# A change to a kernel

A Trainium2 kernel in raw Bass. Each change is traced through the code before it is run; then its result is given, and at the end why.

## The inputs

From the reference program:

~~~python
D_MODEL = 1024
BATCH = 1
SEQ = 1024
DEPTH = 1
DEC_BATCH = 8
DEC_SEQ = 8
PAST_LEN = 8192
PAGE_SIZE = 128
N_META = 16
H_R = 8
HD_R = 64
C_R = H_R * HD_R
D_W_LORA = 64
D_A_LORA = 64
D_G_LORA = 128
P_R = 3 * C_R + D_W_LORA + D_A_LORA + D_G_LORA
LNX_EPS = 64e-5
H_A = 8
H_KV = 4
HD_A = 64
C_A = H_A * HD_A
C_KV = H_KV * HD_A
H_IDX = 8
D_IDX = 64
TOPK_MAX = 256
P_A = C_A + 2 * C_KV + H_IDX * D_IDX + H_IDX + D_IDX
ROPE_THETA = 500000.0
ROT_FRAC = 4
Q_BLOCK = 128
P_G = 2 * D_MODEL
N_IN = P_R + P_A + P_G
D_FF = ((8 * D_MODEL // 3 + 127) // 128) * 128
CONV_W = 3
RMS_EPS = 1e-6
kernel_name = 'hybrid_rwkv7_dsa_step'
~~~

The reference program's inputs, by name, type and shape:

~~~text
x_prompt: float32 [1, 1024, 1024]
x_sample: float32 [8, 8, 1024]
cache_k: float32 [1, 640, 128, 4, 64]
cache_v: float32 [1, 640, 128, 4, 64]
cache_kidx: float32 [1, 640, 128, 64]
state_rwkv: float32 [1, 8, 8, 64, 64]
state_rwkv_shift: float32 [1, 8, 1792]
state_ffn_conv: float32 [1, 8, 2, 2816]
page_table: int32 [8, 64]
meta_tokens: float32 [16, 1024]
norm1_g: float32 [1, 1024]
w_in: float32 [1, 1024, 5448]
rwkv_mu: float32 [1, 1792]
rwkv_w0: float32 [1, 512]
rwkv_w_w2: float32 [1, 64, 512]
rwkv_a0: float32 [1, 512]
rwkv_w_a2: float32 [1, 64, 512]
rwkv_w_g2: float32 [1, 128, 512]
rwkv_k_k: float32 [1, 512]
rwkv_k_a: float32 [1, 512]
rwkv_r_k: float32 [1, 8, 64]
rwkv_lnx_g: float32 [1, 512]
rwkv_lnx_b: float32 [1, 512]
w_br_rwkv: float32 [1, 512, 1024]
w_br_attn: float32 [1, 512, 1024]
w_out: float32 [1, 1024, 1024]
norm2_g: float32 [1, 1024]
w_up: float32 [1, 1024, 5632]
conv_w: float32 [1, 3, 2816]
conv_b: float32 [1, 2816]
w_down: float32 [1, 2816, 1024]
final_norm_g: float32 [1024]
~~~

## The kernel

This version passes the check below. Parts that the changes do not touch are left out, as marked.

~~~python
import concourse.bass as bass
from concourse import mybir
from contextlib import ExitStack
F32 = mybir.dt.float32
I32 = mybir.dt.int32
U32 = mybir.dt.uint32
ALU = mybir.AluOpType
ACT = mybir.ActivationFunctionType
AX = mybir.AxisListType
D = 1024
KD = D // 128
N_META, SEQ = 16, 1024
TP = N_META + SEQ
# ... lines 14 to 27 left out
def project_attention(nc, I, xT, ident, T, k_out, v_out, ki_out, S):
# ... lines 29 to 31 left out
    with ExitStack() as sc:
        sc.enter_context(nc.cleanup_on_exit())
        W = sc.enter_context(nc.sbuf_tensor("pa_W", [128, 4, KD, NC4], F32))
# ... lines 35 to 46 left out
        PG = sc.enter_context(nc.psum_tensor("pa_PG", [128, 4, 512], F32))
        PT = sc.enter_context(nc.psum_tensor("pa_PT", [128, 12, 128], F32))
        PR = sc.enter_context(nc.psum_tensor("pa_PR", [128, 512], F32))
        written, loaded, w_in, x_in = (
            [nc.alloc_semaphore(name=f"pa_{n}{i}") for i in range(k)]
            for n, k in (("written", 2), ("loaded", 3), ("w_in", 5), ("x_in", 3)))
        (g_in, ident_in, cs_in, gained, summed, rooted, gemm_done, copied, roped, turned, stored, spread,
         levelled) = (
            nc.alloc_semaphore(name=f"pa_{n}")
# ... lines 56 to 230 left out
CH = 64
COLS = [(0, 368), (368, 368), (736, 368)]
def prompt_and_project(nc, I, S, E, T, xT, KX, kx_in, ya_out, ya_dram, PM_dram, shift_out, gates, ident):
# ... lines 234 to 241 left out
    with ExitStack() as sc:
        sc.enter_context(nc.cleanup_on_exit())
        def sb(name, shape, dt=F32):
            return sc.enter_context(nc.sbuf_tensor(f"dp_{name}", shape, dt))
# ... lines 246 to 251 left out
        P = sb("P", [128, 4, TP])
# ... lines 253 to 259 left out
        W = sb("W", [128, 2, KD, 256])
# ... lines 261 to 268 left out
        names = ("small_in", "later_in", "dotted", "rectified", "weighted", "scored", "peaked", "expd", "normed", "tiled",
                 "untiled", "summed", "placed", "zeroed", "padded", "turned",
                 "gathered", "masked", "spread", "early_in", "indexed", "product", "copied", "mixed", "sent", "packed", "same_in",
                 "tallied", "totalled")
        (small_in, later_in, dotted, rectified, weighted, scored, peaked, expd, normed, tiled, untiled, summed, placed,
         zeroed, padded, turned, gathered, masked, spread, early_in, indexed, product, copied, mixed, sent, packed,
         same_in, tallied, totalled) = (nc.alloc_semaphore(name=f"dp_{n}") for n in names)
        w_in, gate_out, pm_out, spilled = (
            [nc.alloc_semaphore(name=f"dp_{n}{i}") for i in range(2)]
# ... lines 278 to 280 left out
        HEADS = [(0, None)] + [(j, h) for j in range(1, NQ) for h in range(8)]
# ... lines 282 to 307 left out
        with nc.Block() as block:
            @block.sync
            def _(sp):
# ... lines 311 to 314 left out
                def sends(u):
# ... lines 316 to 321 left out
                    if j == 2 and t < NT:
                        sp.wait_ge(mixed, t + 1)
                        sp.dma_start(PM_dram[t], PMT[:, t % 2]).then_inc(pm_out[t % 2], 16)
                        if t == NT - 1:
                            sp.dma_start(shift_out, SH[:, :, :]).then_inc(sent, 16)
# ... lines 327 to 334 left out
                sp.dma_start(mu[:, :], I["mu"]).then_inc(small_in, 16)
                sp.dma_start(sh[:, :, :], I["shift"]).then_inc(small_in, 16)
# ... lines 337 to 361 left out
                sp.wait_ge(sent, 16)
# ... lines 363 to 502 left out
            def _(act):
# ... lines 504 to 569 left out
                act.wait_ge(zeroed, 1)
                act.wait_ge(small_in, 32)
# ... lines 572 to 594 left out
            def _(pool):
                for i in range(2):
                    pool.memset(PX[:, i, 0:1], 0.0)
                pool.drain().then_inc(zeroed, 1)
# ... lines 599 to 779 left out
def sample_scores(nc, I, E, low, KX, SCT, kx_in, ya_out, sent, PM_dram, SC, ident):
    NR = 4 * 4
    with ExitStack() as sc:
        sc.enter_context(nc.cleanup_on_exit())
        def sb(name, shape, dt=F32):
            return sc.enter_context(nc.sbuf_tensor(f"ss_{name}", shape, dt))
# ... lines 786 to 794 left out
        PW = sc.enter_context(nc.psum_tensor("ss_PW", [128, 2, 512], F32))
        names = ("woven", "turned", "evacuated", "dotted", "rectified", "weighted", "placed", "ready",
                 "own_dotted", "own_rectified", "own_weighted", "own_placed", "own_sent", "low_in")
        (woven, turned, evacuated, dotted, rectified, weighted, placed, ready,
         own_dotted, own_rectified, own_weighted, own_placed, own_sent,
         low_in) = (nc.alloc_semaphore(name=f"ss_{n}") for n in names)
        with nc.Block() as block:
            @block.sync
            def _(sp):
# ... lines 804 to 813 left out
                for p in range(4):
                    sp.wait_ge(placed, 4 * p + 4)
                    for t in range(4):
                        rows = SCT[32 * t:32 * t + 16, p % 2].rearrange("p r n -> p (r n)")
                        early, late = SC[16 * p:16 * p + 16, :], SC[64 + 16 * p:64 + 16 * p + 16, :]
                        if t < 2:
                            sp.dma_start(early[:, 2048 * t:2048 * t + 2048], rows).then_inc(sent[p % 2], 16)
                        elif t == 2:
                            sp.dma_start(early[:, 4096:HALF], rows[:, 0:HALF - 4096]).then_inc(sent[p % 2], 16)
                            sp.dma_start(late[:, 0:6144 - HALF], rows[:, HALF - 4096:]).then_inc(sent[p % 2], 16)
                        else:
                            sp.dma_start(late[:, 6144 - HALF:PAST - HALF], rows).then_inc(sent[p % 2], 16)
# ... lines 826 to 918 left out
            def _(dve):
# ... lines 920 to 925 left out
                def place(r):
                    dve.wait_ge(weighted, r + 1)
                    if r % 4 == 0 and r >= 8:
                        dve.wait_ge(sent[r // 4 % 2], 80)
                    dve.tensor_copy(SCT[:, r // 4 % 2, r % 4, :], PW[:, r % 2, :]).then_inc(placed, 1)
# ... lines 931 to 938 left out
                dve.tensor_copy(SCQ[:, :], PW[:, 0, 0:QS]).then_inc(own_placed, 1)
# ... lines 940 to 948 left out
def rwkv_factors(nc, I, PM_dram, PM, low, F, PL, pats, pats_in, sc_sent):
# ... lines 950 to 955 left out
    with ExitStack() as sc:
        sc.enter_context(nc.cleanup_on_exit())
        def sb(name, shape, dt=F32):
            return sc.enter_context(nc.sbuf_tensor(f"rf_{name}", shape, dt))
# ... lines 960 to 967 left out
        W0, W1, A0, A1, G0, G1, PC = (
            sc.enter_context(nc.psum_tensor(f"rf_P{i}", [128, 512], F32)) for i in range(7))
        PW, PA, PG = (W0, W1), (A0, A1), (G0, G1)
# ... lines 971 to 974 left out
        (small_in, keep_in, hsum_in, k_in, r_in, v_in, squared, sq_done, bounded, rooted, inverted, w_done, a_done,
         g_done, back_done, bonus_done, w_read, a_read, g_read, summed, mapped, normed, bonused, exps,
         bonus_read) = (nc.alloc_semaphore(name=f"rf_{n}") for n in names)
        at = lambda u: (u // 4, u % 4, slice(PARTS[u // 4][0], sum(PARTS[u // 4])), PARTS[u // 4][1])
        with nc.Block() as block:
            @block.sync
            def _(sp):
# ... lines 982 to 986 left out
                for dst, src in ((hback[:, :, :], I["hback32"]), (g2[:, :], I["w_g2"]), (ones[:, :], I["ones_pair"])):
                    sp.dma_start(dst, src).then_inc(small_in, 16)
# ... lines 989 to 993 left out
            def _(pe):
# ... lines 995 to 1001 left out
                def square_sums():
                    pe.wait_ge(hsum_in, 16)
                    for c in range(4):
                        pe.wait_ge(squared, c + 1)
# ... lines 1006 to 1020 left out
                pe.wait_ge(small_in, 16 * 3)
# ... lines 1022 to 1039 left out
            def _(act):
# ... lines 1041 to 1044 left out
                for u in range(NV):
                    j, c, cols, w = at(u)
                    if u == BEFORE:
                        act.wait_ge(k_in, 16)
                        for e in range(4):
                            act.activation(SQ[:, e], PM[:, 4 + e, :], ACT.Square,
                                           scale=vec[:, 2, e:e + 1]).then_inc(squared, 1)
# ... lines 1052 to 1063 left out
                for u in range(NV):
# ... lines 1065 to 1072 left out
                    act.activation(F["G"][:, c, cols], PG[u % 2][:, 0:w], ACT.Copy).then_inc(g_read, 1)
# ... lines 1074 to 1138 left out
def rwkv_chunks(nc, I, PM, F, PL, pats, pats_in, M, soon, s_out, ss_out, yr_dram, ya_dram, SC_dram, gates, ident):
    with ExitStack() as sc:
        sc.enter_context(nc.cleanup_on_exit())
        def sb(name, shape, dt=F32):
            return sc.enter_context(nc.sbuf_tensor(f"rc_{name}", shape, dt))
# ... lines 1144 to 1151 left out
        US = sb("US", [128, 4, CH])
        ST = sb("ST", [128, 4, CH])
        SS = sb("SS", [128, 4, NSEQ, CH])
        big, big2 = (sb(n, [128, NSEQ, CH]) for n in ("big", "big2"))
        var = sb("var", [8, 2, 256])
        SQ = sb("SQ", [128, 4, 256])
        LV = sc.enter_context(nc.psum_tensor("rc_LV", [128, 2, 2, 512], F32))
        G0, G1, C0, C1 = (sc.enter_context(nc.psum_tensor(f"rc_P{i}", [128, 512], F32)) for i in range(4))
        square_of = lambda s: LV[:, s, :, 0:2 * CH].rearrange("p b (e n) -> p b e n", e=2)
        turned_of = lambda s: LV[:, s, :, 2 * CH:4 * CH].rearrange("p b (e n) -> p b e n", e=2)
        in_banks = lambda t: t.rearrange("p (b e) n -> p b e n", b=2)
        names = ("started", "padded", "gram", "g_dve", "g_act", "w1_done", "w1_read", "wt_read", "u_done",
                 "u_read", "y_done", "y_read", "s_done", "s_read", "spread", "ss_done", "ss_read", "ss_new",
                 "ss_in", "mean_done", "centred", "squared", "var_done", "var_read", "deviated", "rooted", "back_done",
                 "gated", "yr_ready")
        (started, padded, gram, g_dve, g_act, w1_done, w1_read, wt_read, u_done, u_read, y_done, y_read,
         s_done, s_read, spread, ss_done, ss_read, ss_new, ss_in, mean_done, centred, squared, var_done, var_read,
         deviated, rooted, back_done, gated, yr_ready) = (nc.alloc_semaphore(name=f"rc_{n}") for n in names)
        yr_out = nc.alloc_semaphore(name="rc_yr_out")
        z_ready, q_done, q_read, z_done = (
            [nc.alloc_semaphore(name=f"rc_{n}{i}") for i in range(2)]
# ... lines 1173 to 1178 left out
        HEADS = (slice(0, 64), slice(64, 128))
        YR = F["B"]
        YC = [(256 * b, 256) for b in range(4)] + [(1024, R - 1024)]
        LASTB = len(YC) - 1
        parts = lambda b: [slice(0, 4)] if b == LASTB else [slice(0, 2), slice(2, 4)]
# ... lines 1184 to 1186 left out
        before = lambda c: sum(levels(x) for x in range(c % 2, c, 2))
# ... lines 1188 to 1200 left out
        with nc.Block() as block:
            @block.sync
            def _(sp):
                sp.dma_start(SS[:, :, :, :], I["state"]).then_inc(ss_in, 16)
                sp.wait_ge(ss_new, 4)
                sp.dma_start(ss_out, SS[:, :, :, :]).then_inc(soon["sent"], 16)
                for b in range(LASTB):
                    c, w = YC[b]
                    if b == 3:
# ... lines 1210 to 1212 left out
                        sp.dma_start(M["YT"][:, 0], yr_dram[:, :, 0:W3]).then_inc(soon["yr_in"], 16)
                        for i in range(2):
                            sp.dma_start(M["WM"][:, i, :], I["wb"][:, i]).then_inc(soon["wm_in"][i], 16)
                            for j in range(2):
                                sp.dma_start(M["G"][:, 2 * i + j, :], gates[KD * j + i][:, 0:W3]
                                             ).then_inc(soon["g_in"][2 * i + j], 16)
                            if i == 0:
                                sp.dma_start(M["YT"][:, 1], ya_dram[:, :, 0:W3]).then_inc(soon["ya_in"], 16)
                        for i in range(2):
                            sp.dma_start(M["XR"][:, i, :], I["xt"][:, i, 0:W3]).then_inc(soon["xr_in"][i], 16)
                        sp.wait_ge(y_done, SHORT)
                        sp.dma_start(M["SC"], SC_dram).then_inc(soon["sc_in"], 16)
                    sp.wait_ge(yr_ready, b + 1)
                    sp.dma_start(yr_dram[:, :, c:c + w], F["G"][:, :, c:c + w]).then_inc(
                        yr_out if b < 2 else soon["sent"], 16)
                sp.wait_ge(s_read, 17)
                sp.dma_start(s_out, ST[:, :, :]).then_inc(soon["sent"], 16)
                c, w = YC[LASTB]
                sp.wait_ge(yr_ready, LASTB + 1)
                sp.dma_start(yr_dram[:, :, c:c + w], F["G"][:, :, c:c + w]).then_inc(soon["sent"], 16)
# ... lines 1233 to 1243 left out
            def _(pe):
# ... lines 1245 to 1250 left out
                def corners(s, at, lhsT, rhs, home):
                    for e in range(2):
                        for b in range(2):
                            p = 2 * b + e
                            for g in range(2):
                                held, out = HEADS[g], HEADS[g ^ b]
                                if home:
                                    held, out = out, held
                                o = at + CH * e
                                last = pe.matmul(LV[out, s, b, o:o + CH], lhsT(held, p), rhs(held, p), start=True, stop=True)
                    return last
                eye = lambda g, p: masks[g, EYE, :]
                of = lambda c, i: lambda g, p: rows(c, g, i, p)
                both = lambda c: lambda g, p: read_and_erase(c, g, p)
                def gram_b(n):
# ... lines 1266 to 1385 left out
                def variance(b, P):
                    w = YC[b][1]
                    pe.wait_ge(squared, min(2 * b + 2, 9))
# ... lines 1389 to 1391 left out
                def back(b, h, P):
                    w = YC[b][1]
                    pe.wait_ge(rooted, b + 1)
# ... lines 1395 to 1400 stand in the diff
                    x, n = c + 1, c + 2
                    chain = c >= 0
                    ahead = 0 <= x < NCK and levels(x) > 2
# ... lines 1404 to 1426 left out
                    if c >= 4:
# ... lines 1428 to 1433 left out
                        if stage == 2:
                            back(b, 0, C1)
# ... lines 1436 to 1446 left out
                    if c >= 4:
# ... lines 1448 to 1451 left out
                        if stage == 2:
                            pe.wait_ge(gated, 2 * b + 1)
                            back(b, 1, C1)
                    if ahead:
                        level_z(x, 4)
                mean(LASTB, 0, G0)
# ... lines 1458 to 1464 stand in the diff
                    c, w = YC[b]
                    ps = parts(b)[h]
                    act.wait_ge(centred, 2 * b + h + 1)
                    if b:
                        act.wait_ge(var_done, b)
                    act.activation(SQ[:, ps, 0:w], YR[:, ps, c:c + w], ACT.Square).then_inc(squared, 1)
# ... lines 1471 to 1474 left out
                for c in range(-2, NCK):
# ... lines 1476 to 1500 left out
                        act.wait_ge(gram, 4 * n + 4)
                        act.activation(BK[:, kept(n)], halves(G1), ACT.Copy).then_inc(g_act, 1)
                    if c >= 4 and c % 4 == 0:
# ... lines 1504 to 1509 stand in the diff
                    "p (o n) -> p o n", o=1).to_broadcast([128, 4, 128])
                one = lambda i: masks[:, i:i + 1, :].to_broadcast([128, 4, CH])
# ... lines 1512 to 1525 left out
                def level_q(n, l):
# ... lines 1527 to 1529 left out
                    dve.tensor_tensor(in_banks(Q2[:, s]), square_of(s), mask, ALU.mult)
                    dve.tensor_copy(in_banks(ZT2[:, s]), turned_of(s))
                    dve.drain().then_inc(q_read[s], 1)
                def level_z(n, l):
# ... lines 1534 to 1536 left out
                    dve.tensor_tensor(z, z, square_of(s), ALU.add).then_inc(z_ready[s], 1)
# ... lines 1538 to 1575 left out
                def gate(b, h, P):
                    c, w = YC[b]
                    ps = parts(b)[h]
                    n = ps.stop - ps.start
                    dve.wait_ge(back_done, 2 * b + h + 1)
                    z = in_parts((big, big2)[h][:, :, :].rearrange("p b n -> p (b n)"), n, w)
                    dve.tensor_tensor(z, YR[:, ps, c:c + w], in_parts(P, n, w), ALU.mult)
                    dve.drain().then_inc(gated, 1)
                    for i, p in enumerate(range(4)[ps]):
                        dve.scalar_tensor_tensor(z[:, i], z[:, i], lng[:, p:p + 1], F["RKK"][:, p, c:c + w],
                                                 ALU.mult, ALU.add)
                    dve.drain()
                    dve.tensor_tensor(F["G"][:, ps, c:c + w], z, F["G"][:, ps, c:c + w], ALU.mult)
                    if ps.stop == 4:
                        dve.drain().then_inc(yr_ready, 1)
                dve.wait_ge(pats_in, 16 * 6)
                dve.wait_ge(started, 1)
                for c in range(-2, NCK):
# ... lines 1594 to 1615 left out
                    if c >= 4:
# ... lines 1617 to 1621 left out
                        if stage == 2:
                            gate(b, 0, C1)
# ... lines 1624 to 1633 left out
                    if c >= 4:
# ... lines 1635 to 1638 left out
                            invert(b)
                        if stage == 2:
                            gate(b, 1, C1)
                    if ahead:
# ... lines 1643 to 1651 stand in the diff
BY_POOL, LISTED, FLIP, F0 = 12, 3, 12, 14
CUTS = ((0, 0), (0, 7), (1, 4))
CHUNKS = ((0, 8), (8, 16), (16, NF))
# ... lines 1655 to 1657 left out
W3 = 368
def merge_tiles(base, arena):
    return {
        "HT": base[:, 0:NF * W3].rearrange("p (f n) -> p f n", f=NF),
# ... lines 1662 to 1667 left out
        "YT": arena[:, 4416:7360].rearrange("p (j k n) -> p j k n", j=2, k=4),
        "G": arena[:, 7360:8832].rearrange("p (i n) -> p i n", i=4),
        "WM": arena[:, 8832:10880].rearrange("p (i n) -> p i n", i=2),
# ... lines 1671 to 1684 left out
def tail(nc, I, S, M, soon, gates, yr_dram, ya_dram, v_out, conv_out, y, ident):
    W = W3
    PW = TP - 2 * W
    HALF_F = NF // 2
    H = W // 2
    with ExitStack() as sc:
        sc.enter_context(nc.cleanup_on_exit())
        def sb(name, shape, dt=F32):
            return sc.enter_context(nc.sbuf_tensor(f"tl_{name}", shape, dt))
        KV, SC, VAL, IDX, YT, G, WM, XR = (M[n] for n in ("KV", "SC", "VAL", "IDX", "YT", "G", "WM", "XR"))
        slot256 = lambda i: M["rest"][0:64, 256 * i:256 * i + 256]
        VB, IB, keep, key, hit0, hit1 = (slot256(i) for i in range(6))
        K2, PG2, H2a, H2b, ROW2 = (M["rest"][:, 1536 + 128 * i:1664 + 128 * i] for i in range(5))
        HT, X1, XN, TQ, C, BC, SQ = (M[n] for n in ("HT", "X1", "XN", "TQ", "C", "BC", "SQ"))
        cst, cw, gains = (M[n] for n in ("cst", "cw", "gains"))
# ... lines 1700 to 1723 left out
        QF, E8 = sb("QF", [128, 2, 2, 128]), sb("E8", [64, 2, 128])
        P = sb("P", [128, 2, NK])
        PTS = sb("PTS", [128, 2, 3, 128])
# ... lines 1727 to 1733 stand in the diff
        RAW = [WU[:, 0], WU[:, 1], M["raw"]]
        WS, TX, HB = (M[n] for n in ("WS", "TX", "HB"))
        part1, part2, part3, part5 = (M["parts"][:, i] for i in range(4))
        AA = T[:, :, :, :].rearrange("p a i n -> p (a i n)")[:, 0:2 * 386].rearrange("p (a n) -> p a n", a=2)
# ... lines 1738 to 1757 stand in the diff
        freed = [nc.alloc_semaphore(name=f"tl_freed{i}") for i in range(3)]
# ... lines 1759 to 1766 stand in the diff
                order += [("branch", g, u) for u in range(16)] + [("out", g, t) for t in range(KD)]
            if 0 < g < 3:
                order += [("rows", g - 1, i) for i in range(6)]
# ... lines 1770 to 1777 left out
        LAST_BANKS = ((K1, PSS, PY), (PSUM_S, BANK_A, BANK_B))
# ... lines 1779 to 1805 left out
        with nc.Block() as block:
            @block.sync
            def _(sp):
                def load_wm(i):
# ... lines 1810 to 1813 left out
                    if q < KD:
                        sp.wait_ge(branched, 16 * ((i - 2) // 16) + 2 * q + 2)
                    else:
                        sp.wait_ge(projected, KD * ((i - 2) // 16) + q - KD + 1)
                    src = I["wb"][:, m] if m < KD else I["wo"][:, m - KD]
                    sp.dma_start(WM[:, i % 2, :], src).then_inc(wm_in[i % 2], 16)
                def load_gate(u):
# ... lines 1821 to 1823 left out
                    sp.wait_ge(merged, u - 3)
                    sp.dma_start(G[:, u % 4, :], gates[KD * (i % 2) + i // 2][:, col(g)]).then_inc(g_in[u % 4], 16)
                def load_x(i):
                    if i < 2:
                        return
                    sp.wait_ge(x1_done, 16 * ((i - 2) // KD) + (i - 2) % KD + 1)
                    sp.dma_start(XR[:, i % 2, :], I["xt"][:, i % KD, col(i // KD)]).then_inc(xr_in[i % 2], 16)
# ... lines 1831 to 1846 left out
                def load_block(n):
                    if n < 2:
                        sp.wait_ge(b_done, 2 * NF - 1 + n)
                    elif n == 2:
                        sp.wait_ge(branched, 48)
# ... lines 1852 to 1857 left out
                for g in range(3):
                    if g == 1:
                        sp.wait_ge(branched, 16)
                    if g == 2:
                        sp.wait_ge(summed, 16)
                    if g:
                        sp.dma_start(YT[:, 0], yr_dram[:, :, col(g)]).then_inc(yr_in, 16)
                        load_wm(16 * g)
                        load_gate(16 * g)
                        w = W if g < 2 else PW
                        sp.dma_start(YT[:, 1, :, 0:w], ya_dram[:, :, W * g:W * g + w]).then_inc(ya_in, 16)
                    else:
                        sp.wait_ge(sent, 16 * 5)
                        sp.dma_start(late[:, :], I["late"]).then_inc(late_in, 16)
                        for dst, src in ((ones[:, :], I["ones_all"]), (gains, I["gains"])):
                            sp.dma_start(dst, src).then_inc(small_in, 16)
# ... lines 1874 to 1878 left out
                    if g == 0:
                        for dst, src in ((pti[0:64, :], I["pt_query"]), (pti[64:128, :], I["pt_query"]),
                                         (own[:, :], I["own"]), (QTS[:, :, :], S["qT"]), (KTS[:, :, :], S["kT"]),
                                         (VN[:, :], v_out[TP:R, :])):
                            sp.dma_start(dst, src).then_inc(list_in, 16)
# ... lines 1884 to 1905 left out
                for b, (r, n) in enumerate(row_blocks):
                    sp.wait_ge(last_read, b + 1)
                    sp.wait_ge(last_scaled, b + 1)
                    sp.dma_start(y[W * 2 + r:W * 2 + r + n, :], LROW[0:n, b, :]).then_inc(last_out, 16)
                for i in range(2):
                    sp.wait_ge(y_out[i], 16 * 6)
                sp.wait_ge(last_out, 16 * 3)
                sp.wait_ge(conv_sent, 16)
            @block.tensor
            def _(pe):
# ... lines 1916 to 1920 left out
                def sum_tile(n, t):
                    pe.wait_ge(squared, KD * n + t + 1)
                    if t == 0 and n:
                        pe.wait_ge(rooted, n)
                    pe.matmul(PSUM_S[:, 0:W], ones[:, :], SQ[:, t % 2, :], start=t == 0,
                              stop=t == KD - 1).then_inc(sq_used, 1)
                def sums(n, first):
# ... lines 1928 to 1931 left out
                    pe.wait_ge(totalled, (LAST - 1) * (n - BY_PE + 1))
                    pe.wait_ge(rooted, n)
                    pe.matmul(PSUM_S[:, 0:W], ones[:, :], TOTAL[:, :], start=True, stop=False).then_inc(sq_used, 1)
# ... lines 1935 to 1941 stand in the diff
                            pe.wait_ge(wm_in[i % 2], 16 * (i // 2 + 1))
                        if t == 0:
                            pe.wait_ge((yr_in, ya_in)[j], 16 * (g + 1))
                            if g == 2 and j == 1:
                                pe.wait_ge(joined, 1)
                        out = take("branch", g, u)
                        for k in range(4):
                            o = 512 * j + 128 * k
                            last = pe.matmul(out[:, 0:W], WM[:, i % 2, o:o + 128], YT[:, j, k, :],
                                             start=k == 0, stop=k == 3)
                        last.then_inc(branched, 1)
                def project(g):
                    for t in range(KD):
                        i = 16 * g + KD + t
                        pe.wait_ge(wm_in[i % 2], 16 * (i // 2 + 1))
                        out = take("out", g, t)
                        for k in range(KD):
                            if t == 0:
                                pe.wait_ge(merged, 16 * g + 2 * k + 2)
                            last = pe.matmul(out[:, 0:W], WM[:, i % 2, 128 * k:128 * k + 128], MT[:, k, :],
                                             start=k == 0, stop=k == KD - 1)
                        last.then_inc(projected, 1)
# ... lines 1964 to 1981 left out
                def last_rows():
                    pe.wait_ge(gained, 6)
# ... lines 1984 to 1987 left out
                    pe.wait_ge(gained, KD)
                    last_turn(6, (0, 1, 2))
                    for b in range(3):
                        last_turn(7, (b,)).then_inc(last_turned, 1)
                    pe.wait_ge(d_taken, 2 * NBL)
                    pe.wait_ge(totalled, (LAST - 1) * 3 + LAST)
                    pe.wait_ge(squared, KD * 6)
# ... lines 1995 to 1997 left out
                    last.then_inc(last_summed, 1)
# ... lines 1999 to 2128 left out
                for g in range(3):
                    branch(g)
                    if g == 0:
                        pe.wait_ge(small_in, 32)
# ... lines 2133 to 2137 left out
                    for f in range(NF):
                        if g == 1 and f == FLIP:
                            pe.wait_ge(rows_done, 1)
                            pe.transpose(PSS[:, 0:128], ROW2, ident[:, :]).then_inc(flipped, 1)
                        for j in range(2):
                            if g == 1 and f >= F0:
                                s = 2 * (f - F0) + j
                                if s == 0:
                                    pe.wait_ge(list_in, 16 * 6)
# ... lines 2147 to 2158 left out
                for n in range(NBL):
                    block3(n)
                    if n == NBL - 3:
# ... lines 2162 to 2165 left out
                        pe.wait_ge(gained, 2)
                        for t in range(2):
                            last_turn(t, range(3))
                    if n == NBL - 2:
                        pe.wait_ge(gained, 4)
                        for t in range(2, 4):
                            last = last_turn(t, range(3))
                        last.then_inc(last_turned, 1)
# ... lines 2174 to 2196 left out
            def _(act):
                def square(i):
# ... lines 2199 to 2205 left out
                    act.wait_ge(x1_done, i + 1)
# ... lines 2207 to 2209 left out
                    act.activation(to, X1[:, t, :], ACT.Square).then_inc(squared, 1)
# ... lines 2211 to 2226 left out
                def read_a(g, f):
# ... lines 2228 to 2247 left out
                    else:
                        q = pa[:, PW:W].rearrange("p (b q) -> p b q", q=QS)
# ... lines 2250 to 2252 left out
                        act.activation(CL[:, f, 0, :], pa[:, PW - 2:PW], ACT.Copy)
# ... lines 2254 to 2268 left out
                def slot(s):
# ... lines 2270 to 2276 left out
                    if s >= 2 and s % 2 == 0 and s < 34:
# ... lines 2278 to 2281 left out
                        act.activation(P[:, h % 2, :], PSS[:, 0:NK], ACT.Exp, bias=st[:, h % 2, 1:2],
                                       scale=HD ** -0.5, accum_out=st[:, h % 2, 2:3])
                        act.drain().then_inc(expd, 1)
                    if s >= 3 and s % 2 == 1 and s < 35:
# ... lines 2286 to 2289 left out
                        act.activation(PTS[:, h % 2, 0:2, :], PY[:, 0:256].rearrange("p (t c) -> p t c", t=2),
                                       ACT.Copy)
                        act.activation(PTS[0:TS, h % 2, 2, :], PY[0:TS, 256:384], ACT.Copy)
# ... lines 2293 to 2317 left out
                    act.activation(CC[:, f % 2, :], CC[:, f % 2, :], ACT.Gelu).then_inc(curved3, 1)
                def open_gate(i):
                    act.wait_ge(g_in[i % 4], 16 * (i // 4 + 1))
# ... lines 2321 to 2327 stand in the diff
                    for t in range(KD):
                        square(16 * g + t)
                    root(2 * g)
# ... lines 2331 to 2371 left out
                act.wait_ge(last_summed, 1)
                act.wait_ge(xn_done, KD * 5)
                act.activation(RS[:, 0:2], SUM3[:, 0:2], ACT.Sqrt, bias=eps[:, 0:1], scale=1.0 / D)
                act.activation(RS[0:112, 2:3], SUM3[0:112, 2:3], ACT.Sqrt, bias=eps[0:112, 0:1],
                               scale=1.0 / D).then_inc(last_rooted, 1)
                act.wait_ge(last_inverted, 1)
                act.wait_ge(last_turned, 1)
                for b, (r, n) in enumerate(row_blocks):
                    act.activation(LROW[0:n, b, 0:512], LAST_BANKS[0][b][0:n, :], ACT.Copy,
                                   scale=RS[0:n, b:b + 1]).then_inc(last_read, 1)
            @block.gpsimd
            def _(pool):
                pool.wait_ge(sent, 16 * 5)
                pool.memset(AL[:, :], 0.0)
                pool.memset(eps[:, :], EPS)
                pool.drain().then_inc(zeroed, 1)
# ... lines 2388 to 2406 left out
                pool.wait_ge(x1_done, 24)
# ... lines 2408 to 2452 left out
            def _(dve):
# ... lines 2454 to 2469 left out
                def branch(g, u):
# ... lines 2471 to 2473 left out
                    dve.wait_ge(g_ready, i + 1)
                    dve.wait_ge(branched, i + 1)
# ... lines 2476 to 2484 left out
                    dve.drain().then_inc(merged, 1)
                def project(g, t):
                    i = KD * g + t
                    dve.wait_ge(xr_in[i % 2], 16 * (i // 2 + 1))
                    dve.wait_ge(projected, i + 1)
                    dve.tensor_tensor(X1[:, t, :], XR[:, i % 2, :], bank("out", g, t)[:, 0:W], ALU.add)
                    dve.drain().then_inc(x1_done, 1)
                    dve.drain().then_inc(freed[use["out", g, t] % 3], 1)
                def add_down(g, t):
                    dve.wait_ge(half_done, 2 * KD * g + 2 * t + 2)
                    dve.tensor_tensor(X1[:, t, :], X1[:, t, :], bank("down", g, t)[:, 0:W], ALU.add)
                    dve.drain().then_inc(x1_done, 1)
                    dve.drain().then_inc(freed[use["down", g, t] % 3], 1)
                def total(n, t):
                    if n >= BY_PE and 1 <= t < LAST + (n == 5):
                        dve.wait_ge(squared, KD * n + t + 1)
# ... lines 2501 to 2511 left out
                def lists():
                    dve.tensor_scalar(IDX[64:128, :], IDX[64:128, :], float(HALF), None, ALU.add)
                    dve.drain().then_inc(listed, 1)
                    dve.wait_ge(list_in, 16 * 6)
# ... lines 2516 to 2622 left out
                def multiply(n):
# ... lines 2624 to 2629 left out
                    dve.tensor_tensor(to[:, 0:PW], CC[:, f % 2, 0:PW], BB[:, f % 2, 0:PW], ALU.mult)
                    dve.tensor_tensor(to[:, PW:W].rearrange("p (b q) -> p b q", q=QS),
                                      CC[:, f % 2, PW:PW + 80].rearrange("p (b q) -> p b q", q=10)[:, :, 2:10],
                                      BB[:, f % 2, PW:W].rearrange("p (b q) -> p b q", q=QS), ALU.mult)
# ... lines 2634 to 2660 left out
                def take_rest(n):
                    what = BLOCKS3[n]
                    if what[0] == "up":
# ... lines 2664 to 2670 left out
                        m = PW - H
                        dve.tensor_tensor(AA[:, f % 2, 2 + H:2 + PW], part2[:, n % 2, 0:m], BANK_D[:, 0:m], ALU.add)
# ... lines 2673 to 2676 left out
                    else:
# ... lines 2678 to 2685 left out
                        if what[1] == 2:
                            dve.drain().then_inc(x1_done, 2)
                def gain(p):
                    for t in (2 * p, 2 * p + 1):
                        if t % 2:
                            dve.wait_ge(right_done, NBL - 3 + p)
# ... lines 2692 to 2701 stand in the diff
                            dve.wait_ge(sc_in, 16)
                            dve.wait_ge(late_in, 16)
                            dve.wait_ge(sent, 16 * 5)
# ... lines 2705 to 2722 left out
                    if g == 0:
                        dve.wait_ge(small_in, 32)
# ... lines 2725 to 2744 left out
                    for t in range(KD):
# ... lines 2746 to 2753 left out
                        if g == 0:
                            if t == 0:
                                steps(62, 64)
# ... lines 2757 to 2762 stand in the diff
                    at_once = BLOCKS3[n] == ("down", 2, 0)
                    if after_up:
                        convolve(BLOCKS3[n - 1][1])
# ... lines 2766 to 2782 left out
                dve.wait_ge(last_rooted, 1)
                dve.reciprocal(RS[:, 0:2], RS[:, 0:2])
                dve.reciprocal(RS[0:112, 2:3], RS[0:112, 2:3])
                dve.drain().then_inc(last_inverted, 1)
                for b, (r, n) in enumerate(row_blocks):
                    dve.wait_ge(last_turned, b + 2)
                    dve.tensor_scalar(LROW[0:n, b, 512:D], LAST_BANKS[1][b][0:n, :], RS[0:n, b:b + 1], None,
                                      ALU.mult).then_inc(last_scaled, 1)
def program(nc, I, O, stop=99):
    ctx = ExitStack()
    with ctx:
        def sb(name, shape, dt=F32):
            return ctx.enter_context(nc.sbuf_tensor(name, shape, dt))
# ... lines 2796 to 2802 left out
        SC = scratch("SC_dram", (128, HALF))
# ... lines 2804 to 2813 left out
        SCT = early[:, 4096:8192].rearrange("p (a r n) -> p a r n", a=2, r=4)
        F = {n: early[:, 4 * R * i:4 * R * i + 4 * R].rearrange("p (c r) -> p c r", c=4)
             for i, n in enumerate(("B", "G", "RKK"))}
# ... lines 2817 to 2823 stand in the diff
            T = {"QT": sh("QT", [128, 4, R]), "QIT": early[:, 8832:13248].rearrange("p (c r) -> p c r", c=4),
                 "KT": PML.rearrange("p (a n) -> p a n", a=2),
                 "KIT": sh("KIT", [128, R]), "V": sh("V", [128, NB, 256]), "WI": sh("WI", [128, NB, 8])}
# ... lines 2827 to 2832 left out
        M = merge_tiles(base, arena)
        with ExitStack() as hold:
            def sr(name, shape):
                return hold.enter_context(nc.sbuf_tensor(name, shape, F32))
            PL = sr("PL", [128, 4, 25])
            pats = {"masks": sr("masks", [128, 18, CH]), "seqm": sr("seqm", [128, NSEQ]), "lng": sr("lng", [128, 4]),
                    "pairs": sr("pairs", [128, 128]), "hsum": sr("hsum", [128, 4, 8]), "hback": sr("hback", [8, 4, 128])}
            pats_in = nc.alloc_semaphore(name="pats_in")
            rwkv_factors(nc, I, PM_dram, PM, low, F, PL, pats, pats_in, sc_sent)
            rwkv_chunks(nc, I, PM, F, PL, pats, pats_in, M, soon, O["state_p"], O["state_s"], yr_dram, ya_dram, SC, gates,
                        ident)
        tail(nc, I, S, M, soon, gates, yr_dram, ya_dram, O["v"], O["conv"], O["y"], ident)
def shape_constants():
    import numpy as np
    f = np.float32
# ... lines 2848 to 2952 left out
~~~

## The check

Each version is built for the chip and then run in the instruction-level simulator with its race detector on. The run must end, and the outputs must be finite and agree with the reference within bounds. A version can fail by a data race, a semaphore race, a deadlock, NaN or inf, wrong values, a read of memory that it has not written, or a refusal by the build. The simulator fills memory that was never written with NaN and refuses most reads of bytes that still belong to an earlier tile.

## Change 1, to the kernel above

~~~diff
--- before.py
+++ after.py
@@ -1395,6 +1395,15 @@
                     for n, p in enumerate(range(4)[parts(b)[h]]):
                         last = pe.matmul(P[:, w * n:w * n + w], hback[:, p, :], var[:, b % 2, 0:w], start=True, stop=True)
                     last.then_inc(back_done, 1)
+                def first_merge(j, out):
+                    if j == 0:
+                        pe.wait_ge(soon["wm_in"][0], 16)
+                    pe.wait_ge(soon[("yr_in", "ya_in")[j]], 16)
+                    for k in range(4):
+                        o = 512 * j + 128 * k
+                        last = pe.matmul(out[:, 0:W3], M["WM"][:, 0, o:o + 128], M["YT"][:, j, k, :],
+                                         start=k == 0, stop=k == 3)
+                    last.then_inc(soon["branched"], 1)
                 pe.wait_ge(pats_in, 16 * 6)
                 pe.wait_ge(started, 1)
                 for c in range(-2, NCK):
@@ -1458,7 +1467,9 @@
                 back(LASTB - 1, 0, LV[:, 0, 0])
                 back(LASTB - 1, 1, LV[:, 0, 1])
                 variance(LASTB, G1)
+                first_merge(0, LV[:, 1, 0])
                 back(LASTB, 0, C1)
+                first_merge(1, LV[:, 1, 1])
             @block.scalar
             def _(act):
                 def squares(b, h):
@@ -1504,6 +1515,10 @@
                         squares(c // 4 - 1, 1)
                 squares(LASTB, 0)
                 root(LASTB)
+                for u in range(4):
+                    act.wait_ge(soon["g_in"][u], 16)
+                    act.activation(M["G"][:, u, :], M["G"][:, u, :], ACT.Sigmoid)
+                    act.drain().then_inc(soon["g_ready"], 1)
             @block.vector
             def _(dve):
                 two = lambda i: masks[:, i:i + 2, :].rearrange("p a n -> p (a n)").rearrange(
@@ -1643,9 +1658,9 @@
                         level_z(x, 4)
                 centre(LASTB, 0, G0)
                 gate(LASTB - 1, 0, LV[:, 0, 0])
-                gate(LASTB - 1, 1, LV[:, 0, 1])
                 variance(LASTB, G1)
                 invert(LASTB)
+                gate(LASTB - 1, 1, LV[:, 0, 1])
                 gate(LASTB, 0, C1)
 NF = DFF // 128
 NK = TOPK + TS
@@ -1727,7 +1742,7 @@
         st = sb("st", [128, 2, 4])
         YQ = sb("YQ", [128, 256])
         YAS = sb("YAS", [128, 4, TS])
-        R0, R1, R2, PSUM_S, K0, K1, PSS, PY = (
+        PSUM_S, K0, R0, R1, R2, K1, PSS, PY = (
             sc.enter_context(nc.psum_tensor(f"tl_P{i}", [128, 512], F32)) for i in range(8))
         RB, KB, PV = (R0, R1, R2), (K0, K1), PSUM_S
         WARM = sb("WARM", [128, 1])
@@ -1738,20 +1753,20 @@
         CC, BB = M["CC"], M["BB"]
         BANK_A, BANK_B, BANK_D, BANK_E = R0, R1, R2, K0
         LROW = WU[:, :, :].rearrange("p i n -> p (i n)")[:, 0:3 * D].rearrange("p (b n) -> p b n", b=3)
-        names = ("small_in", "list_in", "late_in", "zeroed", "branched", "merged",
+        names = ("small_in", "list_in", "late_in", "zeroed", "merged",
                  "projected", "x1_done", "squared",
                  "totalled", "sq_used", "rooted", "xn_done", "turned", "row_read", "a_done",
                  "a_read", "b_done", "b_read", "convolved", "curved", "ht_done", "half_done", "conv_in", "conv_last", "conv_sent",
                  "listed", "moved", "keyed", "spread", "rows_done", "flipped", "placed_list", "q_ready", "k_turned",
                  "evacuated", "q_scored", "peaked", "expd", "normed", "tiled", "untiled", "summed", "y_kept", "y_turned", "y_done", "joined",
-                 "g_ready", "gained", "last_turned", "last_summed", "last_rooted", "last_inverted", "last_read",
+                 "gained", "last_turned", "last_summed", "last_rooted", "last_inverted", "last_read",
                  "last_scaled", "last_out", "a_made", "a_taken", "b_made", "b_taken", "d_made", "d_taken", "e_made",
                  "e_taken", "right_done", "tx_done", "edged", "a_right", "tapped", "conv3", "curved3", "multiplied", "pair_done")
-        (small_in, list_in, late_in, zeroed, branched, merged, projected, x1_done, squared,
+        (small_in, list_in, late_in, zeroed, merged, projected, x1_done, squared,
          totalled, sq_used, rooted, xn_done, turned, row_read, a_done, a_read, b_done, b_read, convolved, curved, ht_done,
          half_done, conv_in, conv_last, conv_sent, listed, moved, keyed, spread, rows_done, flipped, placed_list, q_ready,
          k_turned, evacuated, q_scored, peaked, expd, normed, tiled, untiled, summed, y_kept, y_turned, y_done, joined,
-         g_ready, gained, last_turned, last_summed, last_rooted, last_inverted, last_read, last_scaled, last_out,
+         gained, last_turned, last_summed, last_rooted, last_inverted, last_read, last_scaled, last_out,
          a_made, a_taken, b_made, b_taken, d_made, d_taken, e_made, e_taken, right_done, tx_done, edged, a_right,
          tapped, conv3, curved3, multiplied, pair_done) = (
              nc.alloc_semaphore(name=f"tl_{n}") for n in names)
@@ -1759,8 +1774,8 @@
         wu_in, wd_in, kv_in, y_out, raw_in, sum_made = (
             [nc.alloc_semaphore(name=f"tl_{n}{i}") for i in range(k)]
             for n, k in (("wu_in", 2), ("wd_in", 3), ("kv_in", 4), ("y_out", 2), ("raw_in", 3), ("sum_made", 4)))
-        wm_in, g_in, xr_in, yr_in, ya_in, sc_in, sent = (
-            soon[n] for n in ("wm_in", "g_in", "xr_in", "yr_in", "ya_in", "sc_in", "sent"))
+        wm_in, g_in, xr_in, yr_in, ya_in, sc_in, sent, branched, g_ready = (
+            soon[n] for n in ("wm_in", "g_in", "xr_in", "yr_in", "ya_in", "sc_in", "sent", "branched", "g_ready"))
         order = []
         for g in range(4):
             if g < 3:
@@ -1935,7 +1950,7 @@
                     for t in range(LAST, KD):
                         sum_tile(n, t)
                 def branch(g):
-                    for u in range(16):
+                    for u in range(0 if g else 2, 16):
                         t, j = u // 2, u % 2
                         i = 16 * g + t
                         if j == 0:
@@ -2321,7 +2336,7 @@
                     act.activation(G[:, i % 4, :], G[:, i % 4, :], ACT.Sigmoid)
                     act.drain().then_inc(g_ready, 1)
                 for g in range(3):
-                    for u in range(16):
+                    for u in range(0 if g else 4, 16):
                         open_gate(16 * g + u)
                     if g == 0:
                         act.wait_ge(zeroed, 1)
@@ -2692,10 +2707,6 @@
                         dve.tensor_scalar(XN[:, t, :], X1[:, t, :], gains[:, 1, t:t + 1], None,
                                           ALU.mult).then_inc(gained, 1)
                 for g in range(3):
-                    if g == 2:
-                        dve.wait_ge(ya_in, 48)
-                        dve.tensor_copy(YT[:, 1, :, PW:W], YAS[:, :, :])
-                        dve.drain().then_inc(joined, 1)
                     for u in range(16):
                         branch(g, u)
                         if g == 0 and u == 1:
@@ -2757,6 +2768,10 @@
                             if t < KD - 1:
                                 steps(64 + 2 * t, 66 + 2 * t)
                     total(2 * g + 1, KD - 1)
+                    if g == 1:
+                        dve.wait_ge(ya_in, 48)
+                        dve.tensor_copy(YT[:, 1, :, PW:W], YAS[:, :, :])
+                        dve.drain().then_inc(joined, 1)
                     scale(2 * g + 1)
                 for n in range(NBL):
                     after_up = n > 0 and BLOCKS3[n - 1][0] == "up"
@@ -2817,7 +2832,7 @@
         signals = lambda n, k: [nc.alloc_semaphore(name=f"{n}{i}") for i in range(k)]
         kx_in, ya_out, sc_sent = signals("kx_in", 2), signals("ya_out", 2), signals("sc_sent", 2)
         soon = {"wm_in": signals("wm_in", 2), "g_in": signals("g_in", 4), "xr_in": signals("xr_in", 2)}
-        soon.update({n: nc.alloc_semaphore(name=n) for n in ("yr_in", "ya_in", "sc_in", "sent")})
+        soon.update({n: nc.alloc_semaphore(name=n) for n in ("yr_in", "ya_in", "sc_in", "sent", "branched", "g_ready")})
         with ExitStack() as hold:
             def sh(name, shape):
                 return hold.enter_context(nc.sbuf_tensor(name, shape, F32))
~~~

### Trace

1. The hunks, in order.
- `rwkv_chunks` PE: new `first_merge(j, out)`; reads `M["WM"][:, 0]`, `M["YT"][:, j]`; waits `wm_in[0]`, `yr_in`, `ya_in`; increments `soon["branched"]`.
- PE calls: `first_merge(0, LV[:, 1, 0])` after `variance(LASTB, G1)`, `first_merge(1, LV[:, 1, 1])` last.
- ACT: four in-place sigmoids on `M["G"][:, u]`; waits `g_in[u]`, increments `soon["g_ready"]`.
- DVE: `gate(LASTB - 1, 1, ...)` moves behind `invert(LASTB)`; touches `gated`, `yr_ready`, `big2`.
- `tail`: PSUM allocation order becomes `PSUM_S, K0, R0, R1, R2, ...`.
- `branched` and `g_ready` leave the tail's names and come from `soon` (two hunks).
- Tail PE `branch(0)` starts at u=2; tail ACT `open_gate` starts at u=4 for g=0.
- The `YAS` to `YT` copy and `joined` move from the head of g=2 to before `scale(3)`.
- `program` allocates both semaphores in `soon`.

2. Operands of `first_merge`. `wm_in[0]`, `yr_in` and `ya_in` each receive one DMA of 16 in the `b == 3` branch of the SP stream, and PE waits for 16 on each. `WM` has 2048/2 = 1024 columns per slot; `o` runs 0..384 for j=0 and 512..896 for j=1, so `o + 128` ends at 1024. `YT` spans 2944 = 2·4·368 columns. The output is 368 fp32 columns, inside one 512-column bank, with `start` on k=0. These match the tail's matmul for g=0, t=0, i=0.

3. Can the new PE waits deadlock? SP issues those loads before `sp.wait_ge(yr_ready, 4)`. The waits ahead of them are `ss_new` 4, `yr_ready` 1..3 and lines 1210 to 1212, which are left out. `yr_ready` 3 comes from `gate(2, 1, C1)` inside the chunk loop, ahead of the epilogue that holds `first_merge`. The loads depend on nothing the new code produces.

4. Is `LV[:, 1, b]` free when `first_merge` writes it? Its earlier readers are `level_q` and `level_z` on DVE through `square_of(1)` and `turned_of(1)`, all in the chunk loop. PE's `variance(4, G1)` waits `squared >= min(10, 9) = 9`. The ninth square is ACT's `squares(4, 0)`, which waits `centred >= 9`, given by DVE's `centre(LASTB, 0, G0)` after the loop. DVE reads are thus ordered before the write. An ACT read of `LV` in the loop precedes `squares(4, 0)` on the ACT queue, which the Trainium skill page "PSUM — Partial Sum Buffer" describes as strict FIFO. The concurrent gates read `LV[:, 0, 0]`, `LV[:, 0, 1]` and `C1`, other banks, so no collision arises.

5. ACT sigmoids. Each reads a gate only after `g_in[u] >= 16`, writes the same bytes, and signals through `act.drain().then_inc`. `g_ready` reaches 4. In the tail, `open_gate(4)` waits `g_in[0] >= 16 * (4 // 4 + 1) = 32` and raises `g_ready` to 5, which DVE `branch(0, 4)` asks for as `i + 1 = 5`. `load_gate(4)` waits `merged >= 1`, after DVE consumed slot 0. The counts continue unbroken. The removed `open_gate(0..3)` carried only `g_in` waits in the printed lines, and those moved with them.

6. DVE reorder. New order: `gate(3, 0)`, `variance(4)`, `invert(4)`, `gate(3, 1)`, `gate(4, 0)`. `gate(3, 1)` waits `back_done >= 8`, from PE `back(3, 1)`, which needs only `rooted >= 4`. DVE `variance(4)` needs PE `variance(4)`, ACT `root(4)` follows, then `invert(4)`; none prints a wait on `gated` 8. `back(4, 0, C1)` writes C1 and reads `var[:, 0]`, while `back(3, h)` reads `var[:, 1]`. `gate(3, 1)` touches `big2`, `YR` and `F["G"]` columns 768..1023, apart from columns 1024 onward. `yr_ready` still counts 4 then 5 in the same order. The DVE bodies of `variance` and `invert` are left out.

7. Where do the two products lie for the tail? `rwkv_chunks` allocates `LV` first, [128, 2, 2, 512] fp32, four banks: (0,0), (0,1), (1,0), (1,1) as banks 0 to 3 under in-order allocation; then G0, G1, C0, C1. The tail's new order gives `PSUM_S` 0, `K0` 1, `R0` 2, `R1` 3, `R2` 4. `("branch", 0, 0)` and `("branch", 0, 1)` head `order`, and `freed[use % 3]` with `RB` of three maps them to `R0` and `R1`. Physically these are banks 2 and 3, where `first_merge` wrote.

8. Who writes `R0` and `R1` under those names before the first read? Tail DVE runs `for u in range(16): branch(g, u)` unchanged. For u=0 it waits `g_ready >= 1` and `branched >= 1`; both are met on entry, with values 4 and 2 carried over. It then reads the bank of `("branch", 0, 0)`; the read itself is in lines 2476 to 2484, left out, but the old PE product in that bank has no other consumer. Tail PE now begins at u=2, writing `R2`. Its next writes to `R0` and `R1` are u=3 and u=4, through `take`, after the bank is freed by the very reads in question. Lines 2133 onward come after `branch(0)`. So `tl_P2` is read while its bytes were last written as `rc_LV`, a tensor released when the `ExitStack` of `rwkv_chunks` closed. `WM`, `YT` and `G` cross the boundary as views of `arena`, one allocation; the PSUM products cross under a new name. The simulator refuses most reads of bytes that still belong to an earlier tile, and this read occurs on every schedule, at the first DVE step of the tail.

9. `branched` counts elsewhere. Tail PE adds 14 for g=0, total 16, meeting `sp.wait_ge(branched, 16)`. `load_wm(2)` overwrites `WM[:, 0]` after `branched >= 2`, given by the last matmul of `first_merge(1)`; the skill page "TensorE: Matmul & The Clock Gate" states matmuls complete in program order. u=2 has t=1, so it waits `wm_in[1] >= 16` and skips the `t == 0` waits on `yr_in` and `ya_in`; PE made those waits in `first_merge`. Skipping `take` for uses 0 and 1 drops no needed wait, since no earlier tail use exists.

10. The reordering of the other banks. `PSUM_S` and `K0` now sit on the old `LV[:, 0]` banks. `sum_tile` opens `PSUM_S` with `start=t == 0` before a read; the first uses of `K0` are left out.

11. The moved `YAS` copy. DVE now waits `ya_in >= 48` before `scale(3)`. The third `ya_in` DMA follows `sp.wait_ge(summed, 16)` and the SP loads of g=1, which may include down-weight loads; those feed `add_down`, which DVE finishes before this point. The copy writes columns `PW` = 304 to 368, the DMA columns 0 to 304. PE's g=1 reads of `YT` ended at `branched` 32, which DVE already awaited. The ordering with the writer of `YAS` lies in lines left out.

12. Weighing. The counts of `branched` and `g_ready` hold, and no printed wait forms a cycle. The riskiest ordered access, the write to `LV[:, 1, 0]`, is closed by `squared >= 9`. The certain fault is step 8: the read of `R0` with no write under that name. It comes at the start of the tail, ahead of any possible trouble in step 11. The forecast is a refused read of bytes held by an earlier tile.

Verdict before the run: it reads memory that it has not written, or goes out of bounds (chance of passing: 22 in 100).

### Result

The version read memory that it had not written, or went out of bounds.

~~~text
RuntimeError: Attempt to read data for psum tensor tl_P2 (id: 22) accessed memory that's potentially conflicting with
  - rc_LV (line 1158, 
~~~

## Why change 1 failed

Another version passed the same check. Against the failing version (the hunks that bear on the fault; 2 others are left out):

~~~diff
--- before.py
+++ after.py
@@ -1155,10 +1155,10 @@
         big, big2 = (sb(n, [128, NSEQ, CH]) for n in ("big", "big2"))
         var = sb("var", [8, 2, 256])
         SQ = sb("SQ", [128, 4, 256])
-        LV = sc.enter_context(nc.psum_tensor("rc_LV", [128, 2, 2, 512], F32))
+        LV = (sc.enter_context(nc.psum_tensor("rc_LV", [128, 2, 512], F32)), soon["banks"])
         G0, G1, C0, C1 = (sc.enter_context(nc.psum_tensor(f"rc_P{i}", [128, 512], F32)) for i in range(4))
-        square_of = lambda s: LV[:, s, :, 0:2 * CH].rearrange("p b (e n) -> p b e n", e=2)
-        turned_of = lambda s: LV[:, s, :, 2 * CH:4 * CH].rearrange("p b (e n) -> p b e n", e=2)
+        square_of = lambda s: LV[s][:, :, 0:2 * CH].rearrange("p b (e n) -> p b e n", e=2)
+        turned_of = lambda s: LV[s][:, :, 2 * CH:4 * CH].rearrange("p b (e n) -> p b e n", e=2)
         in_banks = lambda t: t.rearrange("p (b e) n -> p b e n", b=2)
         names = ("started", "padded", "gram", "g_dve", "g_act", "w1_done", "w1_read", "wt_read", "u_done",
                  "u_read", "y_done", "y_read", "s_done", "s_read", "spread", "ss_done", "ss_read", "ss_new",
@@ -1464,12 +1464,12 @@
                     if ahead:
                         level_z(x, 4)
                 mean(LASTB, 0, G0)
-                back(LASTB - 1, 0, LV[:, 0, 0])
-                back(LASTB - 1, 1, LV[:, 0, 1])
+                back(LASTB - 1, 0, LV[0][:, 0])
+                back(LASTB - 1, 1, LV[0][:, 1])
                 variance(LASTB, G1)
-                first_merge(0, LV[:, 1, 0])
+                first_merge(0, LV[1][:, 0])
                 back(LASTB, 0, C1)
-                first_merge(1, LV[:, 1, 1])
+                first_merge(1, LV[1][:, 1])
             @block.scalar
             def _(act):
                 def squares(b, h):
@@ -1742,8 +1742,9 @@
         st = sb("st", [128, 2, 4])
         YQ = sb("YQ", [128, 256])
         YAS = sb("YAS", [128, 4, TS])
-        PSUM_S, K0, R0, R1, R2, K1, PSS, PY = (
-            sc.enter_context(nc.psum_tensor(f"tl_P{i}", [128, 512], F32)) for i in range(8))
+        R0, R1 = soon["banks"][:, 0], soon["banks"][:, 1]
+        R2, PSUM_S, K0, K1, PSS, PY = (
+            sc.enter_context(nc.psum_tensor(f"tl_P{i}", [128, 512], F32)) for i in range(6))
         RB, KB, PV = (R0, R1, R2), (K0, K1), PSUM_S
         WARM = sb("WARM", [128, 1])
         RAW = [WU[:, 0], WU[:, 1], M["raw"]]
@@ -2854,6 +2855,7 @@
                     "pairs": sr("pairs", [128, 128]), "hsum": sr("hsum", [128, 4, 8]), "hback": sr("hback", [8, 4, 128])}
             pats_in = nc.alloc_semaphore(name="pats_in")
             rwkv_factors(nc, I, PM_dram, PM, low, F, PL, pats, pats_in, sc_sent)
+            soon["banks"] = ctx.enter_context(nc.psum_tensor("banks", [128, 2, 512], F32))
             rwkv_chunks(nc, I, PM, F, PL, pats, pats_in, M, soon, O["state_p"], O["state_s"], yr_dram, ya_dram, SC, gates,
                         ident)
         tail(nc, I, S, M, soon, gates, yr_dram, ya_dram, O["v"], O["conv"], O["y"], ident)
~~~

`first_merge(0, LV[:, 1, 0])` and `first_merge(1, LV[:, 1, 1])` write two products into `rc_LV`, whose `ExitStack` closes with `rwkv_chunks`. `tail` allocates `tl_P0` onward afresh; `R0` is third in `PSUM_S, K0, R0, ...`, so it is `tl_P2`. PE's `range(0 if g else 2, 16)` skips u=0 and u=1, while DVE still runs `branch(0, 0)`, its waits met by the carried `branched` 2 and `g_ready` 4. The message names the tensors, not the instruction; the reader is likely that `branch(0, 0)`, whose read is not printed. The rule is the checker's, shown in the message: most reads under a new name of bytes last held by another tensor are refused. Before the change, tail PE wrote `R0` itself at u=0.

The repair allocates `soon["banks"]` in `ctx`, which outlives both functions, and uses it as `LV[1]` and as `R0, R1`. Writer and reader share one tensor by construction, which cures the dependence on allocation order.

The Trainium skill page "PSUM — Partial Sum Buffer" states that PSUM data stays until overwritten. The message shows that `tl_P2` overlaps `rc_LV`, not that it is `LV[:, 1, 0]`; if it is, as in-order allocation makes likely, only the checker objects. Not run on a chip.

The trace in hindsight. Step 8 decided it: `tl_P2` is read while its bytes belong to `rc_LV`, the pair the message names. Step 7 assumed in-order bank allocation and the mapping from `order` to `RB`; the message confirms the overlap with `rc_LV`, not the bank. Step 8 inferred the read from left-out lines. Steps 3, 6, 10 and 11 rested partly on left-out lines, and step 9 on the unprinted `take`. The passing version's printed hunks leave the shared `branched` and `g_ready` and the moved `YAS` copy alone. The two hunks left out must cover `corners` and the DVE gates, which index `LV` as one tensor, so the doubts about the shared counts and the copy close for the simulator only. The order of the DVE gates is not printed and the tail's banks are ordered differently again, so the doubts of steps 6 and 10 stay open.

To carry over. When a producer is hoisted into an earlier function, check that its PSUM result lives in one tensor allocated in a scope covering both writer and reader. A new tensor placed on the same bank by allocation order has not been written under its own name.
